# A change to a kernel

A Trainium2 kernel in Tile for eight cores. Each change is traced through the code before it is run; then its result is given, and at the end why.

## The inputs

From the reference program:

~~~python
D_MODEL = 1024
BATCH = 1
SEQ = 512
DEPTH = 2
GRID_W = 64
CTX_LEN = 256
HEAD_DIM = 64
N_HEADS = D_MODEL // HEAD_DIM
A_HEADS = 3 * N_HEADS // 8
A_KV = 2
B_HEADS = N_HEADS // 4
C_HEADS = N_HEADS - A_HEADS - B_HEADS
C_KV = 2
MIX_WIDTH = N_HEADS * HEAD_DIM
WINDOW = 128
A_BLOCK = 128
NA_KH = 8
NA_KW = 16
NA_QCOLS = 16
NA_SLAB = NA_QCOLS + NA_KW
C_BLOCK = 128
FFN_HIDDEN = ((8 * D_MODEL + 3 * 256 - 1) // (3 * 256)) * 256
ROPE_THETA = 10000.0
EPS = 1e-6
NEG_INF = -1e30
_IN_WIDTHS = (A_HEADS * HEAD_DIM, A_KV * HEAD_DIM, A_KV * HEAD_DIM,
              B_HEADS * HEAD_DIM, B_HEADS * HEAD_DIM, B_HEADS * HEAD_DIM,
              C_HEADS * HEAD_DIM, C_KV * HEAD_DIM, C_KV * HEAD_DIM)
IN_WIDTH = sum(_IN_WIDTHS)
IN_SPLIT_POINTS = tuple(int(v) for v in np.cumsum(_IN_WIDTHS)[:-1])
kernel_name = 'hymba_style_diffusion_hybrid_block'
_drawn_inputs = setup_float32
def setup_float32(seed: int = 0) -> dict:
    key = jax.random.key(0)
    ks = jax.random.split(key, 17)
    f32 = jnp.float32
    def nrm(k, shape, s):
        return jax.random.normal(k, shape, f32) * s
    return {
        'x': nrm(ks[0], (BATCH, SEQ, D_MODEL), 1.0),
        'c': nrm(ks[1], (BATCH, D_MODEL), 1.0),
        'ctx': nrm(ks[2], (BATCH, CTX_LEN, D_MODEL), 1.0),
        'c_ctx': nrm(ks[3], (D_MODEL,), 1.0),
        'w_mod': nrm(ks[4], (DEPTH, D_MODEL, 6 * D_MODEL), 0.5 * D_MODEL ** -0.5),
        'b_mod': nrm(ks[5], (DEPTH, 6 * D_MODEL), 0.01),
        'norm_attn': 1.0 + nrm(ks[6], (DEPTH, D_MODEL), 0.01),
        'norm_ffn': 1.0 + nrm(ks[7], (DEPTH, D_MODEL), 0.01),
        'w_in': nrm(ks[8], (DEPTH, D_MODEL, IN_WIDTH), D_MODEL ** -0.5),
        'qk_norm': 1.0 + nrm(ks[9], (DEPTH, 6, HEAD_DIM), 0.01),
        'sink': nrm(ks[10], (DEPTH, A_HEADS), 0.5),
        'rpb': nrm(ks[11], (DEPTH, B_HEADS, 2 * NA_KH - 1, 2 * NA_KW - 1), 0.1),
        'w_out': nrm(ks[12], (DEPTH, MIX_WIDTH, D_MODEL), MIX_WIDTH ** -0.5),
        'w_gate': nrm(ks[13], (DEPTH, D_MODEL, FFN_HIDDEN), D_MODEL ** -0.5),
        'w_up': nrm(ks[14], (DEPTH, D_MODEL, FFN_HIDDEN), D_MODEL ** -0.5),
        'w_down': nrm(ks[15], (DEPTH, FFN_HIDDEN, D_MODEL), FFN_HIDDEN ** -0.5),
    }
def setup_float32(seed=0):
    import zlib
    import numpy as np
    out = dict(_drawn_inputs(seed))
    spreads = {}
    factors = {'b_mod': 4.519, 'norm_attn': 8.0, 'norm_ffn': 8.0, 'qk_norm': 8.0, 'sink': 8.0, 'rpb': 8.0}
    for name, (base, spread) in spreads.items():
        noise = np.random.default_rng([zlib.crc32(name.encode()), seed]).standard_normal(out[name].shape)
        drawn = base * np.exp(spread * noise) if base else spread * noise
        out[name] = __import__('jax').numpy.asarray(drawn.astype(out[name].dtype))
    for name, factor in factors.items():
        out[name] = (out[name] * factor).astype(out[name].dtype)
    return out
def setup_inputs():
    return {k: jnp.asarray(v).astype(jnp.bfloat16) for k, v in setup_float32(0).items()}
~~~

## The kernel

This version passes the check below.

~~~python
import numpy as np
import ml_dtypes
import concourse.bass as bass
from concourse import mybir
AF = mybir.ActivationFunctionType
OP = mybir.AluOpType
AX = mybir.AxisListType.X
bf = mybir.dt.bfloat16
f16 = mybir.dt.float16
f32 = mybir.dt.float32
f32r = mybir.dt.float32r
ALL = ("core_a", "core_b", "hbm")
GROUPS = [list(range(8))]
NEG = -1e30
EPS = 1e-6
HT = (128, 128, 96)
def input_shard_spec():
    return {
        "w_gate": (None, None, ALL),
        "w_up": (None, None, ALL),
        "w_down": (None, ALL, None),
    }
def _tables():
    p = np.arange(128)
    d = p % 64
    q = (p // 64) * 64 + 63 - d
    cb = np.zeros((128, 384), np.float32)
    cb[:, 0:128] = np.eye(128)
    cb[:, 128:256] = 1.0
    cb[p, 256 + q] = 1.0
    cf = np.zeros((128, 256), np.float32)
    for m in range(128):
        if m % 64 < 32:
            cf[m + 32, m] = -1.0
        else:
            cf[m - 32, m] = 1.0
    cf[:, 128:256] = (p[:, None] // 64) == (p[None, :] // 64)
    t = np.arange(512)
    inv = 10000.0 ** (-np.arange(16, dtype=np.float32) / 16)
    ang = np.concatenate([(t // 64)[:, None] * inv, (t % 64)[:, None] * inv], -1).astype(np.float32)
    cs = np.zeros((3, 128, 1024), np.float32)
    cs[0, :, :512] = np.cos(ang)[:, d % 32].T
    cs[0, :, 512:] = np.sin(ang)[:, d % 32].T
    cs[1, :, :512] = 1.0
    cs[2] = cs[0]
    c = np.arange(896)
    bb = np.zeros((3, 128, 896), np.float32)
    bb[0] = np.where(np.abs(c[None] - 384 - q[:, None]) <= 128, 0, NEG)
    ws = np.clip(q % 64 - 8, 0, 48)[:, None]
    kc = (c % 64)[None]
    bb[1] = np.where((kc >= ws) & (kc < ws + 16), 0, NEG)
    pc = np.zeros((8, 128, 16), np.float32)
    for r in range(8):
        ty = 0 if r < 3 else (1 if r < 5 else 2)
        for l in range(2):
            pc[r, l * 6 + 2 * ty, l * 2] = 0.125
            pc[r, l * 6 + 2 * ty + 1, l * 2 + 1] = 1.0
            for h in range(2):
                if ty == 0:
                    pc[r, l * 6 + 2 * r + h, 4 + l * 2 + h] = 1.0
                else:
                    pc[r, :, 8 + l * 2 + h] = NEG
        pc[r, :, 12] = 1.0 if ty == 1 else 0.0
    b16 = ml_dtypes.bfloat16
    return cb.astype(b16), np.eye(128).astype(np.float16), cf, cs, bb.astype(b16), pc
def kernel(tc, ins, outs):
    nc = tc.nc
    V, A, T, G = nc.vector, nc.scalar, nc.tensor, nc.gpsimd
    cb_n, i16_n, cf_n, cs_n, bb_n, pc_n = _tables()
    cb_d = nc.inline_tensor(cb_n, "tcb")
    i16_d = nc.inline_tensor(i16_n, "ti16")
    cf_d = nc.inline_tensor(cf_n, "tcf")
    cs_d = nc.inline_tensor(cs_n, "tcs")
    bb_d = nc.inline_tensor(bb_n, "tbb")
    pc_d = nc.inline_tensor(pc_n, "tpc")
    pid = nc.sync.partition_id()
    memo = {}
    def table(vals):
        v = vals[0]
        for i in range(1, 8):
            if vals[i] != vals[i - 1]:
                if i not in memo:
                    memo[i] = pid >= i
                v = memo[i] * (vals[i] - vals[i - 1]) + v
        return v
    Q0 = [0, 128, 256, 640, 768, 1408, 1536, 1664]
    K0 = [384, 384, 448, 896, 1024, 1792, 1792, 1856]
    K1 = [384, 448, 448, 960, 1088, 1792, 1856, 1856]
    V0 = [512, 512, 576, 1152, 1280, 1920, 1920, 1984]
    V1 = [512, 576, 576, 1216, 1344, 1920, 1984, 1984]
    TYPE = [0, 0, 0, 1, 1, 2, 2, 2]
    from contextlib import ExitStack
    with ExitStack() as st:
        st.enter_context(nc.allow_non_contiguous_dma(reason="small tables"))
        P = st.enter_context(tc.sbuf_pool(name="pers", bufs=1))
        W = st.enter_context(tc.sbuf_pool(name="work", bufs=1))
        W2 = st.enter_context(tc.sbuf_pool(name="work2", bufs=2))
        W3 = st.enter_context(tc.sbuf_pool(name="work3", bufs=3))
        W4 = st.enter_context(tc.sbuf_pool(name="work4", bufs=4))
        DR = st.enter_context(tc.tile_pool(name="dram", bufs=1, space=bass.MemoryType.DRAM))
        PS = st.enter_context(tc.psum_pool(name="ps1", bufs=8))
        sync = nc.sync.dma_start
        def bank(dt=f32, n=512):
            return PS.tile([128, n], dt, name="bank", tag="bank")
        def pt(shape, dt, name, tag=None):
            return P.tile(shape, dt, name=name, tag=tag or name)
        st.enter_context(tc.manual_schedule(engines={
            mybir.EngineType.PE, mybir.EngineType.DVE, mybir.EngineType.Activation, mybir.EngineType.SP}))
        A.preload_act_table_set("natural_log_exp_and_others")
        def krows(ap):
            return ap.rearrange("(k p) c -> p k c", p=128)
        crow = pt([16, 128], bf, "crow")
        sync(out=crow[0:8, :], in_=ins["c"][0, :].rearrange("(k p) -> k p", p=128))
        nc.scalar.dma_start(out=crow[8:16, :], in_=ins["c_ctx"][:].rearrange("(k p) -> k p", p=128))
        brow = pt([96, 128], bf, "brow")
        nc.scalar.dma_start(out=brow[:], in_=ins["b_mod"][:, :].rearrange("l (j p) -> (l j) p", p=128))
        grow = pt([32, 128], bf, "grow")
        nc.scalar.dma_start(out=grow[0:16, :], in_=ins["norm_attn"][:, :].rearrange("l (j p) -> (l j) p", p=128))
        nc.scalar.dma_start(out=grow[16:32, :], in_=ins["norm_ffn"][:, :].rearrange("l (j p) -> (l j) p", p=128))
        cb = pt([128, 384], bf, "cb")
        sync(out=cb[:], in_=cb_d[:, :])
        wm0 = pt([128, 8, 256], bf, "wm0", "wm0")
        sync(out=wm0[:], in_=krows(ins["w_mod"][0])[:, :, bass.ds(pid * 256, 256)])
        xa = [None] * 3
        for s, src in ((2, ins["ctx"][0]), (0, ins["x"][0, 0:256]), (1, ins["x"][0, 256:512])):
            xa[s] = pt([128, 2, 1024], bf, f"xa{s}", f"x{s}")
            sync(out=xa[s][:], in_=src.rearrange("(t p) d -> p t d", p=128))
        i16 = pt([128, 128], f16, "i16")
        sync(out=i16[:], in_=i16_d[:, :])
        pc = pt([128, 16], f32, "pc")
        sync(out=pc[:], in_=pc_d[bass.ds(pid, 1)].rearrange("o p f -> (o p) f"))
        qkrow = pt([12, 64], bf, "qkrow")
        sync(out=qkrow[:], in_=ins["qk_norm"][:, :, :].rearrange("l j d -> (l j) d"))
        sinkc = pt([12, 1], bf, "sinkc")
        sync(out=sinkc[:], in_=ins["sink"][:, :].rearrange("l h -> (l h)").unsqueeze(1))
        rrow = pt([60, 31], bf, "rrow")
        for l in range(2):
            sync(out=rrow[30 * l:30 * l + 30, :],
                 in_=ins["rpb"][l, bass.ds(table([0, 0, 0, 0, 2, 2, 2, 2]), 2)].rearrange("h r j -> (h r) j"))
        def load_win(l):
            w = pt([128, 8, 384], bf, f"win{l}")
            src = krows(ins["w_in"][l])
            for h in range(2):
                queue(w[:, 4 * h:4 * h + 4, 0:128], src[:, 4 * h:4 * h + 4, bass.ds(table(Q0), 128)])
            for i, tb in enumerate((K0, K1, V0, V1)):
                queue(w[:, :, 128 + 64 * i:192 + 64 * i], src[:, :, bass.ds(table(tb), 64)])
            return w
        pending = []
        def queue(dst, src):
            pending.append((dst, src))
        def feed(gate, n=1):
            for i in range(min(n, len(pending))):
                dst, src = pending.pop(0)
                if i == 0:
                    e = dst
                    while len(e.shape) > 2:
                        e = e[:, 0]
                    V.tensor_copy(e[0:1, 0:1], gate)
                sync(out=dst, in_=src)
        win = [load_win(0)]
        cf = pt([128, 256], f32, "cf")
        queue(cf[:], cf_d[:, :])
        zd = DR.tile([60, 128], bf, name="zd")
        braw = []
        def load_bias(l):
            w = pt([128, 29, 64], bf, f"braw{l}", ("braw", "wm0")[l])
            for up in range(2):
                base = zd[:]
                src = bass.AP(base.tensor, base.offset + (30 * l + 1 - up) * 128,
                              [[1, 64], [128, 29], [1, 64]])
                queue(w[64 * up:64 * up + 64], src)
            braw.append(w)
        cs = pt([128, 1024], f32, "cs")
        queue(cs[:], cs_d[bass.ds(table(TYPE), 1)].rearrange("o p f -> (o p) f"))
        wm1 = pt([128, 8, 512], bf, "wm1", "wm")
        for h in range(2):
            queue(wm1[:, 4 * h:4 * h + 4], krows(ins["w_mod"][0])[:, 4 * h:4 * h + 4, bass.ds(pid * 512 + 2048, 512)])
        load_bias(0)
        bb = pt([128, 896], bf, "bb")
        queue(bb[:], bb_d[bass.ds(table(TYPE), 1)].rearrange("o p f -> (o p) f"))
        xrow = [pt([32, 1024], bf, f"xrow{s}", ("x3", "xr1", "xr2")[s]) for s in range(3)]
        for s, src in ((2, ins["ctx"][0, bass.ds(pid * 32, 32)]), (0, ins["x"][0, bass.ds(pid * 32, 32)]),
                       (1, ins["x"][0, bass.ds(pid * 32 + 256, 32)])):
            queue(xrow[s][:], src)
        def load_out(l):
            w = pt([128, 8, 1024], bf, f"wout{l}", "wout")
            for h in range(8):
                queue(w[:, h, :], ins["w_out"][l, 128 * h:128 * h + 128])
            return w
        def load_ffn(l):
            g = pt([128, 8, 352], bf, f"wg{l}")
            u = pt([128, 8, 352], bf, f"wu{l}")
            for w, n in ((g, "w_gate"), (u, "w_up")):
                for h in range(2):
                    queue(w[:, 4 * h:4 * h + 4], krows(ins[n][l])[:, 4 * h:4 * h + 4])
            d = pt([128, 3, 1024], bf, f"wd{l}")
            for h in range(2):
                queue(d[:, h, :], ins["w_down"][l, 128 * h:128 * h + 128])
            queue(d[0:96, 2, :], ins["w_down"][l, 256:352])
            return g, u, d
        load_bias(1)
        wout = [load_out(0)]
        wffn = [load_ffn(0)]
        I = cb[:, 0:128]
        ONES = cb[:, 128:256]
        J = cb[:, 256:384]
        epsc = pt([128, 1], f32, "epsc")
        V.memset(epsc[:], EPS)
        sg = pt([16, 128], f32, "sg")
        cc_ = pt([16, 128], f32, "cclamp")
        V.tensor_scalar(cc_[:], crow[:], -40.0, None, OP.max)
        A.activation(sg[:], cc_[:], AF.Exp, scale=-1.0)
        A.activation(sg[:], sg[:], AF.Ln, bias=1.0)
        A.activation(sg[:], sg[:], AF.Exp, scale=-1.0)
        sc = pt([16, 128], f32, "sc")
        V.tensor_tensor(sc[:], cc_[:], sg[:], OP.mult)
        sch = pt([16, 128], bf, "sch")
        V.tensor_copy(sch[:], sc[:])
        scl = pt([16, 128], bf, "scl")
        V.tensor_tensor(scl[:], sc[:], sch[:], OP.subtract)
        b = bank()
        T.matmul(b[:, 0:16], lhsT=sch[:], rhs=I[0:16, 0:16], start=True, stop=True)
        T.matmul(b[:, 16:32], lhsT=scl[:], rhs=I[0:16, 0:16], start=True, stop=True)
        sc4 = pt([128, 8, 4], bf, "sc4")
        V.tensor_copy(sc4[:].rearrange("p k (c s) -> p c s k", c=2),
                      b[:, 0:32].rearrange("p (c s k) -> p c s k", c=2, s=2))
        def gather(dst, src, ns):
            with tc.collective(replica_groups=GROUPS, shared_outs=[dst], sems=1) as cc:
                inc = cc.remote_dma_broadcast_einops(dst, src, remote_sem=cc.sems[0], repeat="R p f -> S p R f")
                cc.wait_inc(cc.sems[0], inc, acquire=[dst], expected_ns=ns)
        def a2a(dst, src, pat, ns):
            with tc.collective(replica_groups=GROUPS, shared_outs=[dst], sems=1) as cc:
                inc = cc.remote_dma_broadcast_einops(dst, src, remote_sem=cc.sems[0], rearrange=pat)
                cc.wait_inc(cc.sems[0], inc, acquire=[dst], expected_ns=ns)
        vecs = pt([128, 128], f32, "vecs")
        def modulation(w, nj, tag, l, v0, nfeed=0):
            b = bank()
            for j in range(nj):
                for k in range(8):
                    T.matmul(b[:, 4 * j:4 * j + 4], lhsT=w[:, k, j * 128:(j + 1) * 128], rhs=sc4[:, k, :],
                             start=(k == 0), stop=(k == 7))
            m4 = pt([128, nj, 4], f32, f"m4{tag}")
            V.tensor_copy(m4[:], b[:, 0:4 * nj].rearrange("p (j s) -> p j s", j=nj))
            mine = pt([128, nj, 2], f32, f"mmine{tag}")
            V.tensor_tensor(mine[:], m4[:, :, 0:2], m4[:, :, 2:4], OP.add)
            feed(mine[0:1, 0, 0:1], nfeed)
            allm = pt([128, 8, 2 * nj], f32, f"mall{tag}")
            gather(allm[:], mine[:].rearrange("p j s -> p (j s)"), 1000)
            yield
            mv = pt([128, 2, nj, 8], f32, f"mv{tag}")
            bv = vecs[:, 48 * l + 8 * v0:48 * l + 8 * v0 + 8 * nj].unsqueeze(1).broadcast_to([128, 2, 8 * nj])
            V.tensor_tensor(mv[:].rearrange("p s v d -> p s (v d)"),
                            allm[:].rearrange("p r (j s) -> p s (r j)", s=2), bv, OP.add)
            for v, off in ((1, 96), (4, 112)):
                if v0 <= v < v0 + nj:
                    gv = vecs[:, off + 8 * l:off + 8 * l + 8].unsqueeze(1).broadcast_to([128, 2, 8])
                    V.scalar_tensor_tensor(mv[:, :, v - v0, :], mv[:, :, v - v0, :], 1.0, gv, OP.add, OP.mult)
            for v in range(nj):
                M[l, v0 + v] = mv[:, :, v, :]
            yield
        M = {}
        def mvec(l, s, v):
            return M[l, v][:, s // 2, :]
        def bc(ap, n=32):
            return ap.unsqueeze(2).broadcast_to([128, 8, n])
        mod_a = modulation(wm0, 2, "a", 0, 0, 6)
        next(mod_a)
        b = bank()
        T.matmul(b[:, 0:96], lhsT=brow[:], rhs=I[0:96, 0:96], start=True, stop=True)
        T.matmul(b[:, 96:128], lhsT=grow[:], rhs=I[0:32, 0:32], start=True, stop=True)
        V.tensor_copy(vecs[:], b[:, 0:128])
        ss = pt([128, 6], f32, "ss")
        rf = pt([128, 6], f32, "rf")
        xh = [pt([128, 2, 1024], f16, f"xh{s}", ("wg1", "wu1", "wd1")[s]) for s in range(3)]
        h0 = [None] * 3
        def square(s):
            for t in range(2):
                jk = W.tile([128, 1024], bf, name=f"junk{t}")
                i = 2 * s + t
                if t:
                    A.activation(jk[:], xa[s][:, t, :], AF.Square, accum_out=ss[:, i:i + 1])
                else:
                    V.tensor_tensor_reduce(jk[:], xa[s][:, t, :], xa[s][:, t, :], 1.0, 0.0, OP.mult, OP.add,
                                           accum_out=ss[:, i:i + 1])
        def rstd(s):
            c2 = slice(2 * s, 2 * s + 2)
            A.activation(rf[:, c2], ss[:, c2], AF.Ln, scale=1.0 / 1024, bias=epsc[:, 0:1])
            A.activation(rf[:, c2], rf[:, c2], AF.Exp, scale=-0.5)
        def scale(s):
            for t in range(2):
                i = 2 * s + t
                (G if t else V).tensor_scalar(xh[s][:, t, :], xa[s][:, t, :], rf[:, i:i + 1], None, OP.mult)
        hb = {}
        def flip(s):
            hb[s] = []
            for d4 in range(2):
                b = bank(f16, 1024)
                for dd in range(4):
                    for t in range(2):
                        o = 256 * dd + 128 * t
                        T.transpose(b[:, o:o + 128], xh[s][:, t, 512 * d4 + 128 * dd:512 * d4 + 128 * dd + 128], i16[:])
                hb[s].append(b)
        def first_h(s):
            h0[s] = W4.tile([128, 8, 256], f16, name=f"h0{s}", tag="hg")
            for d4 in range(2):
                b = hb[s][d4]
                for dd in range(4):
                    k = 4 * d4 + dd
                    gn, sh = mvec(0, s, 1)[:, k:k + 1], mvec(0, s, 0)[:, k:k + 1]
                    if dd % 2:
                        A.activation(h0[s][:, k, :], b[:, 256 * dd:256 * dd + 256], AF.Identity, scale=gn, bias=sh)
                    else:
                        V.tensor_scalar(h0[s][:, k, :], b[:, 256 * dd:256 * dd + 256], gn, sh, OP.mult, OP.add)
        square(2)
        rstd(2)
        square(0)
        scale(2)
        flip(2)
        rstd(0)
        selb = pt([12, 8], bf, "selb")
        G.tensor_copy(selb[:], pc[0:12, 0:8])
        qk2 = pt([12, 2, 64], bf, "qk2")
        G.tensor_copy(qk2[:], qkrow[:].unsqueeze(1).broadcast_to([12, 2, 64]))
        sk2 = pt([12, 128], bf, "sk2")
        G.tensor_copy(sk2[:], sinkc[:].broadcast_to([12, 128]))
        gq = pt([128, 4], f32, "gq")
        sink = pt([128, 4], f32, "sinkt")
        nsink = pt([128, 4], f32, "nsink")
        def small_vectors():
            b = bank()
            T.matmul(b[:, 0:4], lhsT=qk2[:].rearrange("p a b -> p (a b)"), rhs=selb[:, 0:4], start=True, stop=True)
            T.matmul(b[:, 4:8], lhsT=sk2[:], rhs=selb[:, 4:8], start=True, stop=True)
            V.tensor_copy(gq[:], b[:, 0:4])
            V.tensor_tensor(sink[:], b[:, 4:8], pc[:, 8:12], OP.add)
            V.tensor_scalar(nsink[:], sink[:], -1.0, None, OP.mult)
        Qz = [[pt([128, 256], f32r, f"Qz{s}{j}") for j in range(2)] for s in range(3)]
        for s in range(3):
            G.memset(Qz[s][0][64:128, :].bitcast(f32), 0.0)
            G.memset(Qz[s][1][0:64, :].bitcast(f32), 0.0)
        Kh = [pt([128, 768], f32r, f"Kh{j}") for j in range(2)]
        KROW = (64, 0)
        for j in range(2):
            G.memset(Kh[j][64 - 64 * j:128 - 64 * j, :].bitcast(f32), 0.0)
            G.memset(Kh[j][KROW[j]:KROW[j] + 1, :].bitcast(f32), 1.0)
        Vt = pt([128, 6, 2, 65], f16, "Vt")
        G.memset(Vt[:, :, :, 64:65], 1.0)
        zt = pt([60, 128], bf, "zt")
        G.memset(zt[:], 0.0)
        G.tensor_scalar(zt[:, 48:79], rrow[:], pc[0:60, 12:13], None, OP.mult)
        sync(out=zd[:], in_=zt[:])
        bias = []
        def make_bias(l):
            bt = pt([128, 2, 896], bf, f"bias{l}")
            for h in range(2):
                G.tensor_tensor(bt[:, h, :], braw[l][:, 15 * h:15 * h + 14, :].rearrange("p r c -> p (r c)"), bb[:], OP.add)
            bias.append(bt)
        Rm = pt([128, 128], f32r, "Rm")
        BLK = pt([128, 128], f32r, "BLK")
        xT = [pt([128, 8, 32], f32, f"xT{s}") for s in range(3)]
        def load_residual():
            for s in (2, 0, 1):
                b = bank(bf, 1024)
                for k in range(8):
                    T.transpose(b[:, 32 * k:32 * k + 32], xrow[s][:, 128 * k:128 * k + 128], I[0:32, 0:32])
                A.copy(xT[s][:].rearrange("p a b -> p (a b)"), b[:, 0:256])
        H = [None] * 3
        def norm_gather(l, s, vg):
            gain, shift = mvec(l, s, vg + 1), mvec(l, s, vg)
            sq = W2.tile([128, 8, 32], bf, name="sq")
            A.activation(sq[:], xT[s][:], AF.Square)
            gx = W2.tile([128, 8, 32], f32, name="gx")
            V.tensor_tensor(gx[:], xT[s][:], bc(gain), OP.mult)
            yield
            b = bank()
            for k in range(8):
                T.matmul(b[:, 0:32], lhsT=ONES, rhs=sq[:, k, :], start=(k == 0), stop=(k == 7))
            rs = W2.tile([128, 32], f32, name="rs")
            A.activation(rs[:], b[:, 0:32], AF.Ln, scale=1.0 / 1024, bias=epsc[:, 0:1])
            A.activation(rs[:], rs[:], AF.Exp, scale=-0.5)
            V.tensor_tensor(gx[:], gx[:], rs[:].unsqueeze(1).broadcast_to([128, 8, 32]), OP.mult)
            h = W2.tile([128, 8, 32], f16, name="h")
            V.tensor_tensor(h[:], gx[:], bc(shift), OP.add)
            hg = W4.tile([128, 8, 8, 32], f16, name="hg", tag="hg")
            gather(hg[:].rearrange("p r k t -> p r (k t)"), h[:].rearrange("p k t -> p (k t)"), 3000)
            H[s] = hg
        def rhs_of(hg, k):
            return hg[:, k, :] if len(hg.shape) == 3 else hg[:, :, k, :]
        def proj(l, o, hg, c0):
            for k in range(8):
                T.matmul(o, lhsT=win[l][:, k, c0:c0 + 128], rhs=rhs_of(hg, k), start=(k == 0), stop=(k == 7))
        def qkv(l, s, hg, only_kv=False):
            a0 = 256 if only_kv else 0
            sl = slice(a0, 512)
            b = bank()
            if not only_kv:
                proj(l, b[:, 0:256], hg, 0)
            proj(l, b[:, 256:512], hg, 128)
            sq = W2.tile([128, 512], f32r, name="qsq")
            A.activation(sq[:, sl], b[:, sl], AF.Square)
            tg = W2.tile([128, 512], f32r, name="tg")
            for w in range(1 if only_kv else 0, 2):
                A.activation(tg[:, 256 * w:256 * w + 256], b[:, 256 * w:256 * w + 256], AF.Identity,
                             scale=gq[:, 2 * l + w:2 * l + w + 1])
            bv = bank()
            proj(l, bv[:, 0:256], hg, 256)
            vf = W2.tile([128, 256], f16, name="vf")
            A.copy(vf[:], bv[:, 0:256])
            yield
            b2 = bank()
            T.matmul(b2[:, sl], lhsT=BLK[:], rhs=sq[:, sl], start=True, stop=True)
            rs = W.tile([128, 512], f32, name="qrs")
            A.activation(rs[:, sl], b2[:, sl], AF.Ln, scale=1.0 / 64, bias=epsc[:, 0:1])
            A.activation(rs[:, sl], rs[:, sl], AF.Exp, scale=-0.5)
            y = tg[:].bitcast(f32)
            if s < 2:
                b3 = bank()
                T.matmul(b3[:, sl], lhsT=Rm[:], rhs=tg[:, sl], start=True, stop=True)
                nw = 1 if only_kv else 2
                def r3(ap):
                    return ap.rearrange("p (w t) -> p w t", w=nw)
                def tb(c):
                    return cs[:, c + 256 * s:c + 256 * s + 256].unsqueeze(1).broadcast_to([128, nw, 256])
                t1 = W2.tile([128, 512], f32, name="rt1")
                V.tensor_tensor(r3(t1[:, sl]), r3(y[:, sl]), tb(0), OP.mult)
                t2 = W.tile([128, 512], f32, name="rt2")
                V.tensor_tensor(r3(t2[:, sl]), r3(b3[:, sl]), tb(512), OP.mult)
                V.tensor_tensor(t1[:, sl], t1[:, sl], t2[:, sl], OP.add)
                y = t1[:]
            bt = bank(f16, 1024)
            for t in range(2):
                T.transpose(bt[:, 128 * t:128 * t + 128], vf[:, 128 * t:128 * t + 128], i16[:])
            V.tensor_copy(Vt[:, 2 * s:2 * s + 2, :, 0:64], bt[:, 0:256].rearrange("p (t h d) -> p t h d", t=2, h=2))
            yield
            for j in range(2):
                p = slice(64 * j, 64 * j + 64)
                V.tensor_tensor(Kh[j][p, 256 * s:256 * s + 256], y[p, 256:512], rs[p, 256:512], OP.mult)
            if not only_kv:
                for j in range(2):
                    p = slice(64 * j, 64 * j + 64)
                    V.tensor_tensor(Qz[s][j][p, :], y[p, 0:256], rs[p, 0:256], OP.mult)
                    if l:
                        G.memset(Qz[s][j][KROW[j]:KROW[j] + 1, :].bitcast(f32), 0.0)
        KEYS = ((0, 1, 2, 3, 4, 5), (0, 1, 2, 3, 4, 5), (4, 5))
        PTs, pss, oAs = {}, {}, [None] * 3
        def head(l, s, j):
            keys = KEYS[s]
            nk = len(keys)
            sk = 2 * l + j
            nm = W2.tile([128, 2, 2], f32, name="nm")
            ng = W2.tile([128, 2], bf, name="ng")
            cbk = bank()
            for t in range(2):
                qs = Qz[s][j][:, 128 * t:128 * t + 128]
                if s < 2:
                    big = bank()
                    o = 384 - 256 * s - 128 * t
                    T.matmul(big[:], lhsT=qs, rhs=Kh[j][:, 0:512], start=True, stop=False)
                    T.matmul(big[:], lhsT=J, rhs=bias[l][:, j, o:o + 512], start=False, stop=True)
                    V.tensor_reduce(nm[:, 0, t:t + 1], big[:], AX, OP.max, negate=True)
                T.matmul(cbk[:, 256 * t:256 * t + 256], lhsT=qs, rhs=Kh[j][:, 512:768], start=True, stop=True)
            V.tensor_reduce(nm[:, 1, :], cbk[:].rearrange("p (t k) -> p t k", t=2), AX, OP.max, negate=True)
            if s < 2:
                V.scalar_tensor_tensor(ng[:], nm[:, 0, :], nsink[:, sk:sk + 1], nm[:, 1, :], OP.min, OP.min)
            else:
                V.tensor_scalar(ng[:], nm[:, 1, :], nsink[:, sk:sk + 1], None, OP.min)
            feed(nm[0:1, 1, 0:1], 3 if s == 2 else 4)
            yield
            rb = bank()
            kr = slice(KROW[j], KROW[j] + 1)
            for t in range(2):
                T.matmul(rb[kr, 128 * t:128 * t + 128], lhsT=ng[:, t:t + 1], rhs=I, start=True, stop=True)
            A.copy(Qz[s][j][kr, :], rb[kr, 0:256])
            ps_ = W2.tile([128, 2], f32, name=f"psk{j}")
            A.activation(ps_[:], ng[:], AF.Exp, bias=sink[:, sk:sk + 1])
            pss[s, j] = ps_
            yield
            PT = W3.tile([128, 6, 256], f16, name="PT")
            for k2 in range(nk // 2):
                b = bank()
                for kk in range(2):
                    k = keys[2 * k2 + kk]
                    o = b[:, 256 * kk:256 * kk + 256]
                    T.matmul(o, lhsT=Kh[j][:, 128 * k:128 * k + 128], rhs=Qz[s][j][:], start=True, stop=(k >= 4))
                    if k < 4:
                        for t in range(2):
                            c = 384 - 256 * s - 128 * t + 128 * k
                            T.matmul(o[:, 128 * t:128 * t + 128], lhsT=bias[l][:, j, c:c + 128], rhs=J,
                                     start=False, stop=(t == 1))
                A.activation(PT[:, 2 * k2:2 * k2 + 2, :].rearrange("p a b -> p (a b)"), b[:], AF.Exp)
            PTs[s, j] = PT
        def values(l, s):
            keys = KEYS[s]
            nk = len(keys)
            O = W2.tile([128, 2, 2, 64], f16, name="O")
            b = bank()
            for j in range(2):
                for t in range(2):
                    o = b[:, 65 * (2 * j + t):65 * (2 * j + t) + 65]
                    for ki, k in enumerate(keys):
                        T.matmul(o, lhsT=PTs[s, j][:, ki, 128 * t:128 * t + 128], rhs=Vt[:, k, j, :],
                                 start=(ki == 0), stop=(ki == nk - 1))
            ov = b[:, 0:260].rearrange("p (j t d) -> p j t d", j=2, d=65)
            rc = W2.tile([128, 2, 2], f32, name="rc")
            for j in range(2):
                V.tensor_tensor(rc[:, j, :], ov[:, j, :, 64], pss[s, j][:], OP.add)
            V.reciprocal(rc[:], rc[:])
            for j in range(2):
                V.tensor_tensor(O[:, :, j, :], ov[:, j, :, 0:64], rc[:, j, :].unsqueeze(2).broadcast_to([128, 2, 64]), OP.mult)
            yield
            b = bank(f16, 1024)
            for t in range(2):
                T.transpose(b[:, 128 * t:128 * t + 128], O[:, t].rearrange("p j d -> p (j d)"), i16[:])
            oT = W2.tile([128, 256], f16, name="oT")
            V.tensor_copy(oT[:], b[:, 0:256])
            oA = W2.tile([128, 8, 32], f16, name="oA")
            a2a(oA[:], oT[:], "R p (S f) -> S p R f", 2000)
            oAs[s] = oA
        def out_proj(l, s):
            oA = oAs[s]
            b = bank()
            for k in range(8):
                for r in range(8):
                    T.matmul(b[:, 32 * k:32 * k + 32], lhsT=wout[l][:, r, k * 128:(k + 1) * 128], rhs=oA[:, r, :],
                             start=(r == 0), stop=(r == 7))
            add_residual(l, s, b, 2)
            yield from norm_gather(l, s, 3)
        def add_residual(l, s, b, v):
            t = W2.tile([128, 8, 32], f32, name="go")
            V.tensor_tensor(t[:], b[:, 0:256].rearrange("p (k t) -> p k t", k=8), bc(mvec(l, s, v)), OP.mult)
            V.tensor_tensor(xT[s][:], xT[s][:], t[:], OP.add)
        turn = [0]
        RC = [None] * 3
        def ffn(l, s):
            hg = H[s]
            wg, wu, wd = wffn[l]
            act = W2.tile([128, 3, 256], bf, name="act")
            for m in range(3):
                h = HT[m]
                b = bank()
                for i, w in ((0, wg), (256, wu)):
                    for k in range(8):
                        T.matmul(b[0:h, i:i + 256], lhsT=w[:, k, 128 * m:128 * m + h], rhs=rhs_of(hg, k),
                                 start=(k == 0), stop=(k == 7))
                e = W2.tile([128, 256], f32, name="se")
                gc = W2.tile([128, 256], f32, name="gc")
                V.tensor_scalar(gc[0:h], b[0:h, 0:256], -40.0, None, OP.max)
                A.activation(e[0:h], gc[0:h], AF.Exp, scale=-1.0)
                A.activation(e[0:h], e[0:h], AF.Ln, bias=1.0)
                A.activation(e[0:h], e[0:h], AF.Exp, scale=-1.0)
                gs = W.tile([128, 256], f32, name="gs")
                V.tensor_tensor(gs[0:h], gc[0:h], e[0:h], OP.mult)
                V.tensor_tensor(act[0:h, m, :], b[0:h, 256:512], gs[0:h], OP.mult)
                feed(gs[0:1, 0:1], 2)
                yield
            turn[0] += 1
            part = pt([128, 8, 8, 32], bf, f"part{turn[0]}", f"x{turn[0] % 2}")
            for k2 in range(4):
                b = bank()
                for kk in range(2):
                    k = 2 * k2 + kk
                    for m in range(3):
                        h = HT[m]
                        T.matmul(b[:, 256 * kk:256 * kk + 256], lhsT=wd[0:h, m, k * 128:(k + 1) * 128],
                                 rhs=act[0:h, m, :], start=(m == 0), stop=(m == 2))
                src = b[:].rearrange("p (k r t) -> p r k t", k=2, r=8)
                if k2 % 2:
                    A.copy(part[:, :, 2 * k2:2 * k2 + 2, :], src)
                else:
                    V.tensor_copy(part[:, :, 2 * k2:2 * k2 + 2, :], src)
                if k2 < 3:
                    yield
            rec = pt([128, 8, 256], bf, f"rec{turn[0]}", f"x{2 + turn[0] % 2}")
            a2a(rec[:], part[:].rearrange("p r k t -> p r (k t)"), "R p S f -> S p R f", 3000)
            RC[s] = rec
        def ffn_sum(l, s):
            rec = RC[s]
            b = bank()
            for r in range(8):
                T.matmul(b[:, 0:256], lhsT=I, rhs=rec[:, r, :], start=(r == 0), stop=(r == 7))
            add_residual(l, s, b, 5)
            if l == 0:
                yield from norm_gather(1, s, 0)
                return
            xo = W2.tile([128, 8, 32], bf, name="xo")
            V.tensor_copy(xo[:], xT[s][:])
            yield
            b = bank(bf, 1024)
            for k in range(8):
                T.transpose(b[0:32, 128 * k:128 * k + 128], xo[:, k, :], I)
            yo = W.tile([32, 1024], bf, name="yo")
            V.tensor_copy(yo[:], b[0:32, :])
            ya = pt([32, 8, 1024], bf, f"ya{s}", "wout")
            gather(ya[:], yo[:], 3500)
            sync(out=outs[0][0, 256 * s:256 * s + 256].rearrange("(r p) f -> p r f", p=32), in_=ya[:])
        live = {}
        def go(name, make=None, n=1):
            if name not in live:
                live[name] = make()
            for _ in range(n):
                if next(live[name], "end") == "end":
                    del live[name]
                    return
        def Hd(l, s, j, n=1):
            go(("h", s, j), lambda: head(l, s, j), n)
        def Va(l, s):
            go(("v", s), lambda: values(l, s))
        def Qk(l, s):
            go(("q", s), lambda: qkv(l, s, h0[s] if l == 0 else H[s], l == 1 and s == 2))
        def Op(l, s):
            go(("o", s), lambda: out_proj(l, s))
        def Ff(l, s, n=1):
            go(("f", s), lambda: ffn(l, s), n)
        def Su(l, s):
            go(("s", s), lambda: ffn_sum(l, s))
        next(mod_a)
        first_h(2)
        scale(0)
        square(1)
        flip(0)
        rstd(1)
        first_h(0)
        small_vectors()
        feed(h0[0][0:1, 7, 0:1], 4)
        G.tensor_copy(BLK[:], cf[:, 128:256])
        G.tensor_copy(Rm[:], cf[:, 0:128])
        scale(1)
        Qk(0, 2)
        flip(1)
        Qk(0, 2)
        first_h(1)
        feed(h0[1][0:1, 7, 0:1], 6)
        Qk(0, 0)
        Qk(0, 2)
        Qk(0, 0)
        Hd(0, 2, 0)
        Hd(0, 2, 1)
        Qk(0, 1)
        Qk(0, 0)
        Hd(0, 2, 0)
        Hd(0, 2, 1)
        Qk(0, 1)
        Hd(0, 2, 0)
        Hd(0, 2, 1)
        mod_b = modulation(wm1, 4, "b", 0, 2)
        next(mod_b)
        make_bias(0)
        Qk(0, 1)
        load_residual()
        Va(0, 2)
        wm2 = pt([128, 8, 768], bf, "wm2", "wm")
        for h in range(4):
            queue(wm2[:, 2 * h:2 * h + 2], krows(ins["w_mod"][1])[:, 2 * h:2 * h + 2, bass.ds(pid * 768, 768)])
        win.append(load_win(1))
        def attend(l, mid=lambda i: None):
            Hd(l, 0, 0)
            mid(0)
            Hd(l, 0, 1)
            Hd(l, 0, 0)
            Hd(l, 1, 0)
            Hd(l, 0, 0)
            Hd(l, 0, 1)
            mid(1)
            Hd(l, 1, 1)
            Hd(l, 0, 1)
            Hd(l, 1, 0)
            Va(l, 0)
            Hd(l, 1, 0)
            Va(l, 0)
            Hd(l, 1, 1)
            mid(2)
            Hd(l, 1, 1)
            mid(3)
            Va(l, 1)
            mid(4)
            Va(l, 1)
            Op(l, 0)
        def mid0(i):
            if i == 0:
                Va(0, 2)
            if i == 1:
                next(mod_b)
                make_bias(1)
            if i == 2:
                Op(0, 2)
            if i == 4:
                Op(0, 2)
        attend(0, mid0)
        wffn.append(load_ffn(1))
        wout.append(load_out(1))
        mod_c = modulation(wm2, 6, "c", 1, 0)
        next(mod_c)
        Op(0, 0)
        Op(0, 1)
        Ff(0, 2)
        Op(0, 1)
        Ff(0, 2, 6)
        next(mod_c)
        Ff(0, 0, 7)
        Ff(0, 1)
        Su(0, 2)
        Ff(0, 1)
        Su(0, 2)
        Ff(0, 1)
        Su(0, 0)
        Ff(0, 1, 2)
        Su(0, 0)
        Ff(0, 1, 2)
        feed(xT[0][0:1, 0, 0:1], 99)
        Qk(1, 2)
        Qk(1, 0)
        Qk(1, 2)
        Qk(1, 2)
        Su(0, 1)
        Qk(1, 0)
        Su(0, 1)
        Qk(1, 0)
        Qk(1, 1)
        Qk(1, 1)
        Qk(1, 1)
        attend(1)
        Op(1, 0)
        Op(1, 1)
        Op(1, 1)
        Ff(1, 0, 7)
        Ff(1, 1, 3)
        Su(1, 0)
        Ff(1, 1, 2)
        Su(1, 0)
        Ff(1, 1, 2)
        Su(1, 1)
        Su(1, 1)
        assert not live, live
~~~

## The check

Each version is built for the chip and then run in the instruction-level simulator with its race detector on. The run must end, and the outputs must be finite and agree with the reference within bounds. A version can fail by a data race, a semaphore race, a deadlock, NaN or inf, wrong values, a read of memory that it has not written, or a refusal by the build. The simulator fills memory that was never written with NaN and refuses most reads of bytes that still belong to an earlier tile. Tile gives a tile its slot at its first write; tiles of one tag take their slots in the order in which the code first writes them, while other ready work may be reordered; a deadlock over slots is found when the kernel is built.

## Change 1, to the kernel above

~~~diff
--- before.py
+++ after.py
@@ -172,12 +172,12 @@
             braw.append(w)
         cs = pt([128, 1024], f32, "cs")
         queue(cs[:], cs_d[bass.ds(table(TYPE), 1)].rearrange("o p f -> (o p) f"))
+        load_bias(0)
+        bb = pt([128, 896], bf, "bb")
+        queue(bb[:], bb_d[bass.ds(table(TYPE), 1)].rearrange("o p f -> (o p) f"))
         wm1 = pt([128, 8, 512], bf, "wm1", "wm")
         for h in range(2):
             queue(wm1[:, 4 * h:4 * h + 4], krows(ins["w_mod"][0])[:, 4 * h:4 * h + 4, bass.ds(pid * 512 + 2048, 512)])
-        load_bias(0)
-        bb = pt([128, 896], bf, "bb")
-        queue(bb[:], bb_d[bass.ds(table(TYPE), 1)].rearrange("o p f -> (o p) f"))
         xrow = [pt([32, 1024], bf, f"xrow{s}", ("x3", "xr1", "xr2")[s]) for s in range(3)]
         for s, src in ((2, ins["ctx"][0, bass.ds(pid * 32, 32)]), (0, ins["x"][0, bass.ds(pid * 32, 32)]),
                        (1, ins["x"][0, bass.ds(pid * 32 + 256, 32)])):
@@ -198,7 +198,6 @@
                 queue(d[:, h, :], ins["w_down"][l, 128 * h:128 * h + 128])
             queue(d[0:96, 2, :], ins["w_down"][l, 256:352])
             return g, u, d
-        load_bias(1)
         wout = [load_out(0)]
         wffn = [load_ffn(0)]
         I = cb[:, 0:128]
@@ -289,7 +288,7 @@
         def scale(s):
             for t in range(2):
                 i = 2 * s + t
-                (G if t else V).tensor_scalar(xh[s][:, t, :], xa[s][:, t, :], rf[:, i:i + 1], None, OP.mult)
+                V.tensor_scalar(xh[s][:, t, :], xa[s][:, t, :], rf[:, i:i + 1], None, OP.mult)
         hb = {}
         def flip(s):
             hb[s] = []
@@ -307,7 +306,7 @@
                 for dd in range(4):
                     k = 4 * d4 + dd
                     gn, sh = mvec(0, s, 1)[:, k:k + 1], mvec(0, s, 0)[:, k:k + 1]
-                    if dd % 2:
+                    if d4:
                         A.activation(h0[s][:, k, :], b[:, 256 * dd:256 * dd + 256], AF.Identity, scale=gn, bias=sh)
                     else:
                         V.tensor_scalar(h0[s][:, k, :], b[:, 256 * dd:256 * dd + 256], gn, sh, OP.mult, OP.add)
@@ -352,7 +351,7 @@
         def make_bias(l):
             bt = pt([128, 2, 896], bf, f"bias{l}")
             for h in range(2):
-                G.tensor_tensor(bt[:, h, :], braw[l][:, 15 * h:15 * h + 14, :].rearrange("p r c -> p (r c)"), bb[:], OP.add)
+                (V if l else G).tensor_tensor(bt[:, h, :], braw[l][:, 15 * h:15 * h + 14, :].rearrange("p r c -> p (r c)"), bb[:], OP.add)
             bias.append(bt)
         Rm = pt([128, 128], f32r, "Rm")
         BLK = pt([128, 128], f32r, "BLK")
@@ -463,7 +462,7 @@
                 V.scalar_tensor_tensor(ng[:], nm[:, 0, :], nsink[:, sk:sk + 1], nm[:, 1, :], OP.min, OP.min)
             else:
                 V.tensor_scalar(ng[:], nm[:, 1, :], nsink[:, sk:sk + 1], None, OP.min)
-            feed(nm[0:1, 1, 0:1], 3 if s == 2 else 4)
+            feed(nm[0:1, 1, 0:1], 1)
             yield
             rb = bank()
             kr = slice(KROW[j], KROW[j] + 1)
@@ -620,7 +619,7 @@
         rstd(1)
         first_h(0)
         small_vectors()
-        feed(h0[0][0:1, 7, 0:1], 4)
+        feed(h0[2][0:1, 7, 0:1], 10)
         G.tensor_copy(BLK[:], cf[:, 128:256])
         G.tensor_copy(Rm[:], cf[:, 0:128])
         scale(1)
@@ -628,7 +627,12 @@
         flip(1)
         Qk(0, 2)
         first_h(1)
-        feed(h0[1][0:1, 7, 0:1], 6)
+        feed(h0[0][0:1, 7, 0:1], 15)
+        wm2 = pt([128, 8, 768], bf, "wm2", "wm")
+        for h in range(4):
+            queue(wm2[:, 2 * h:2 * h + 2], krows(ins["w_mod"][1])[:, 2 * h:2 * h + 2, bass.ds(pid * 768, 768)])
+        load_bias(1)
+        win.append(load_win(1))
         Qk(0, 0)
         Qk(0, 2)
         Qk(0, 0)
@@ -647,10 +651,6 @@
         Qk(0, 1)
         load_residual()
         Va(0, 2)
-        wm2 = pt([128, 8, 768], bf, "wm2", "wm")
-        for h in range(4):
-            queue(wm2[:, 2 * h:2 * h + 2], krows(ins["w_mod"][1])[:, 2 * h:2 * h + 2, bass.ds(pid * 768, 768)])
-        win.append(load_win(1))
         def attend(l, mid=lambda i: None):
             Hd(l, 0, 0)
             mid(0)
@@ -679,7 +679,6 @@
                 Va(0, 2)
             if i == 1:
                 next(mod_b)
-                make_bias(1)
             if i == 2:
                 Op(0, 2)
             if i == 4:
@@ -692,11 +691,15 @@
         Op(0, 0)
         Op(0, 1)
         Ff(0, 2)
+        make_bias(1)
         Op(0, 1)
-        Ff(0, 2, 6)
+        Ff(0, 2, 2)
+        Ff(0, 0)
+        Ff(0, 2, 4)
         next(mod_c)
-        Ff(0, 0, 7)
+        Ff(0, 0, 2)
         Ff(0, 1)
+        Ff(0, 0, 4)
         Su(0, 2)
         Ff(0, 1)
         Su(0, 2)
@@ -721,8 +724,10 @@
         Op(1, 0)
         Op(1, 1)
         Op(1, 1)
-        Ff(1, 0, 7)
-        Ff(1, 1, 3)
+        Ff(1, 0, 3)
+        Ff(1, 1)
+        Ff(1, 0, 4)
+        Ff(1, 1, 2)
         Su(1, 0)
         Ff(1, 1, 2)
         Su(1, 0)
~~~

### Trace

1. The hunks, in order.
   - The queue order changes: `load_bias(0)` and `bb` go ahead of `wm1`. The early `load_bias(1)` (tag "wm0") is removed.
   - `scale` runs both halves on the Vector engine, into `xh`.
   - `first_h` splits Scalar and Vector by `d4` instead of `dd % 2`, over the f16 PSUM banks of `flip`.
   - `make_bias(1)` uses the Vector engine instead of GpSimd.
   - `head` feeds 1 item instead of 3 or 4.
   - The feed after `small_vectors` becomes 10 items gated by `h0[2]`. The feed after `first_h(1)` becomes 15 items gated by `h0[0]`.
   - `wm2` (tag "wm"), `load_bias(1)` and `load_win(1)` are now queued right after that feed. The later block that did this is removed.
   - `make_bias(1)` leaves `mid0` for a place after the first `Ff(0, 2)`.
   - The `Ff` calls of both layers are interleaved differently.

2. Queue contents, numbered in the new order. `load_win(0)` gives 2 + 4 = 6 items (1–6). `cf` is 7 and `cs` is 8. `braw0` is 9–10 and `bb` is 11. `wm1` is 12–13 and `xrow` is 14–16. `load_out(0)` is 17–24. `load_ffn(0)` gives 2 + 2 + 3 = 7 items (25–31). Added after the second feed: `wm2` 32–35, `braw1` 36–37, `win1` 38–43. Later come `wffn1` 44–50 and `wout1` 51–58.

3. Does every early consumer follow its pop? `modulation(wm0, ..., 6)` pops 1–6. `feed(h0[2][0:1, 7, 0:1], 10)` pops 7–16, so `cf` is issued before `G.tensor_copy(BLK[:], cf[:, 128:256])`, and `cs`, `bb`, `wm1` and `xrow` are issued too. The `braw0` loads read `zd`, and `sync(out=zd[:], in_=zt[:])` stands above this feed, so the written rows come first. `feed(h0[0][0:1, 7, 0:1], 15)` pops 17–31, and 6 + 10 + 15 = 31 empties the list. Both gates are written by `first_h` beforehand. This part closes.

4. Are the moved operands legal? `scale` has SBUF input and output on the Vector engine. `first_h` reads PSUM with Scalar or Vector and writes SBUF `h0`; both engines may read PSUM, as the Trainium skill's PSUM page states. In `make_bias(1)` both inputs and the output are SBUF tiles starting at partition 0. Nothing is refused here.

5. The pool tag "wm". `wm1 = pt([128, 8, 512], bf, "wm1", "wm")` and `wm2 = pt([128, 8, 768], bf, "wm2", "wm")` both live in `P`, which has `bufs=1`, so one slot serves both. The question is whether the first write of `wm2` can come before the last read of `wm1`. The readers of `wm1` are the matmuls `lhsT=w[:, k, j * 128:(j + 1) * 128]` in `mod_b = modulation(wm1, 4, "b", 0, 2)`, run by `next(mod_b)`.

6. The order of calls after the second feed is: queue `wm2`, `braw1`, `win1`; `Qk(0, 0)`, `Qk(0, 2)`, `Qk(0, 0)`; `Hd(0, 2, 0)`, `Hd(0, 2, 1)`; `Qk(0, 1)`, `Qk(0, 0)`; `Hd(0, 2, 0)`, `Hd(0, 2, 1)`; `Qk(0, 1)`; two more `Hd`; then `next(mod_b)`. The diff leaves the `mod_b` lines where they were. `Qk` contains no feed, so the next pop is in the first stage of `Hd(0, 2, 0)`: `feed(nm[0:1, 1, 0:1], 1)`. The head of `pending` is item 32, `wm2[:, 0:2]`.

7. That pop does `e = dst`, then `e = e[:, 0]`, then `V.tensor_copy(e[0:1, 0:1], gate)`. This is the first write of `wm2`, on the Vector queue, and there `wm2` asks for the slot of "wm". `wm1` took it at item 12 and has not been read yet. Its release waits for all its accessors, and the `mod_b` matmuls are among them.

8. Could the `mod_b` matmuls run ahead and free the slot? `manual_schedule` names PE, DVE, Activation and SP, so the written order holds on these queues. With the Vector queue halted at the copy, the Tensor engine can do the score matmuls of `Hd(0, 2, 1)`, but that head's `V.tensor_reduce(nm[:, 1, :], ...)` and `ng` come after the copy on the Vector queue. Its second stage, `T.matmul(rb[kr, ...], lhsT=ng[:, t:t + 1], ...)`, stands ahead of `mod_b` on the Tensor engine and needs that `ng`. So the matmuls reading `wm1` wait on the Vector engine, which waits for those matmuls. The cycle is closed.

9. Do the numbers depend on a branch or a core? The counts are Python counts, equal on all cores: 31 items, 31 popped, `wm2` first. In the version before, 6 + 4 + 6 = 16 items were popped and the two heads took 3 each from `wout` and what follows, while `wm2` was queued only after `next(mod_b)`, so its write could not precede the reads. The move of the block removed exactly that order.

10. The tag "wm0": `braw1` follows `wm0`, whose readers are in the first stage of `mod_a`, long before item 36. By count, items 34–37 go to the four heads of `attend(0)`, so `braw1` would be written before `make_bias(1)`. `xh` under "wg1", "wu1" and "wd1" is last read in `flip(1)`, before items 44 and up. These close.

11. The `Ff` counts: layer 0, s = 2 is 1 + 2 + 4 = 7; s = 0 is 1 + 2 + 4 = 7; s = 1 is 1 + 1 + 1 + 2 + 2 = 7. Layer 1, s = 0 is 3 + 4 = 7, and s = 1 is 1 + 2 + 2 + 2 = 7. Each generator ends, so `assert not live` would hold. `Ff(0, 0)` starts after `Op(0, 0)` has set `H[0]`.

12. Weighing: the only fault found is the one slot of "wm", claimed by `wm2` in the first head while `wm1` still awaits its only readers further down the same in-order queues. It is met on every schedule and does not depend on timing. Since a deadlock over slots is found when the kernel is built, the forecast is that the build reports the cycle before any simulation, and no wrong value or race is reached.

Verdict before the run: it deadlocks (chance of passing: 3 in 100).

### Result

The version deadlocked.

~~~text
concourse.bass_interp.DeadlockException: Deadlock detected!
Tile wm2_448 (needed by I-511, InstTensorCopy from kernel.py::158) is waiting for a slot of tag 'wm' of pool 'pers' (bufs=1); all of that tag's slots are held by wm1_154.
If the tiles on a line above must be live at the same time, raise bufs= for their tag or give some of them another tag.
Core 0, ins I-512, InstDMACopy from kernel.py::159 deadlocked waiting for instruction I-511, InstTensorCopy from kernel.py::158 to complete in instruction I-512
Core 0, ins I-518, InstTensorReduce from kernel.py::460 deadlocked waiting for instruction I-511, InstTensorCopy from kernel.py::158 to start in instruction I-518
Core 0, ins I-519, InstTensorScalarPtr from kernel.py::464 deadlocked waiting for instruction I-518, InstTensorReduce from kernel.py::460 to complete in instruction I-519
Core 0, ins I-520, InstTensorCopy from kernel.py::158 deadlocked waiting for instruction I-518, InstTensorReduce from kernel.py::460 to complete in instruction I-520
Core 0, ins I-520, InstTensorCopy from kernel.py::158 deadlocked waiting for instruction I-519, InstTensorScalarPtr from kernel.py::464 to start in instruction I-520
Core 0, ins I-521, InstDMACopy from kernel.py::159 deadlocked waiting for instruction I-520, InstTensorCopy from kernel.py::158 to complete in instruction I-521
Core 0, ins I-521, InstDMACopy from kernel.py::159 deadlocked waiting for instruction I-512, InstDMACopy from kernel.py::159 to start in instruction I-521
Core 0, ins I-555, InstTensorTensor from kernel.py::435 deadlocked waiting for instruction I-520, InstTensorCopy from kernel.py::158 to start in instruction I-555
Core 0, ins I-556, InstTensorTensor from kernel.py::435 deadlocked waiting for instruction I-555, InstTensorTensor from kernel.py::435 to start in instruction I-556
Core 0, ins I-557, InstTensorTensor from kernel.py::439 deadlocked waiting for 
~~~

## Trying a fix

Steps 5 to 8 found it: I-511 is the gate copy for `wm2_448`, `wm1_154` holds tag "wm", and I-518 to I-520 belong to the second head. The message is cut after I-557. Two other items must go ahead of `wm2`; `load_bias(1)` queues exactly two.

~~~diff
--- before.py
+++ after.py
@@ -629,8 +629,8 @@
         first_h(1)
         feed(h0[0][0:1, 7, 0:1], 15)
+        load_bias(1)
         wm2 = pt([128, 8, 768], bf, "wm2", "wm")
         for h in range(4):
             queue(wm2[:, 2 * h:2 * h + 2], krows(ins["w_mod"][1])[:, 2 * h:2 * h + 2, bass.ds(pid * 768, 768)])
-        load_bias(1)
         win.append(load_win(1))
         Qk(0, 0)
~~~

The two heads before `mod_b` now pop items 32 and 33, both `braw1`, whose slot `wm0` left after `mod_a`. The four heads of `attend(0)` pop 34 to 37, all of `wm2`, after the `wm1` matmuls and before `mod_c`. The fit is exact, with nothing to spare. `win1` keeps 38 to 43, and no space is added. A second fault hidden by the build stop remains possible, but the later slots and counts close. Chance of passing: 90 in 100.

The patched version passed the check.

The run confirms the build ends and the values agree in the simulator; the patched version was not run on a chip. The patch cures the fault and adds no explicit wait. It gives up the lead of all four pieces of `wm2` over `braw1`: each piece of `wm2` is popped two pops later. "Two other items must go ahead of `wm2`" is too strong: a separate tag, if space allows, or an earlier `next(mod_b)` could also serve. No run tested each hunk alone.

## Why change 1 failed

A tile takes its slot at its first write, as the check's text says, so the first gate copy into `wm2` must wait for the matmuls of `mod_b`, the readers of the tile that holds the slot. In this program Vector work that the Tensor engine needs before those matmuls stood behind that copy, which closed the cycle. Before the change, `wm2` was queued below `next(mod_b)`, so no feed of the first two heads could reach it.

On a chip. The build stops while the instructions are being ordered, so no program exists and nothing reaches a chip.

The trace in hindsight. The forecast was right, by the real cause. Steps 7 and 8 decided it; the printed lines agree with them but end before any Tensor engine instruction.

Step 9 is false in one clause: "the two heads took 3 each from `wout` and what follows". In the kernel before, `load_bias(1)` stood ahead of `load_out(0)`, so the six pops were items 17–22: two pieces of `braw1`, then four of `wout`. The conclusion that `wm2` came after `next(mod_b)` stands. In step 1, "The later block that did this" is too wide: that block queued only `wm2` and `load_win(1)`, while `load_bias(1)` had stood ahead of `load_out(0)`.

The other counts recompute. The failure did not test the doubts closed in steps 3 and 10. The patched version keeps those lines, with `braw1` moved earlier in the queue to items 32–33 and `wm2` at 34–37, and it passed.

To carry over. When a change moves queued loads whose tile reuses a single-slot tag, count the pops between the queueing and the old tile's last reader in program order: if the first pop that reaches the new tile comes before that reader, nothing that the reader, or the work ahead of it on its own in-order queue, needs may stand behind that pop's first write. Placing the pop after the reader is one sure way to meet this.
